# A change to a kernel

A Trainium2 kernel in raw Bass. Each change is traced through the code before it is run; then its result is given, and at the end why.

## The inputs

From the reference program:

~~~python
D_MODEL = 1024
BATCH = 1
SEQ = 1024
DEPTH = 1
CHUNK = 64
GDN_DK = 128
GDN_DV = 128
GDN_HEADS = D_MODEL // GDN_DV
GDN_QK_W = GDN_HEADS * GDN_DK
GDN_V_W = GDN_HEADS * GDN_DV
GDN_CONV = 4
GDN_CONV_W = 2 * GDN_QK_W + GDN_V_W
L2_EPS = 1e-6
RMS_EPS = 1e-6
SWA_HEAD_DIM = 64
SWA_Q_HEADS = D_MODEL // SWA_HEAD_DIM
SWA_KV_HEADS = 2
SWA_GROUP = SWA_Q_HEADS // SWA_KV_HEADS
SWA_Q_W = SWA_Q_HEADS * SWA_HEAD_DIM
SWA_KV_W = SWA_KV_HEADS * SWA_HEAD_DIM
WINDOW = 128
WIN_CHUNKS = WINDOW // CHUNK
N_BUCKETS = 32
MAX_DISTANCE = 128
PROJ_SIZES = (GDN_CONV_W, GDN_V_W, GDN_HEADS, GDN_HEADS, SWA_Q_W, SWA_KV_W, SWA_KV_W, D_MODEL, D_MODEL)
PROJ_WIDTH = sum(PROJ_SIZES)
N_GROUPS = 4
EXPERTS_PER_GROUP = 8
N_EXPERTS = N_GROUPS * EXPERTS_PER_GROUP
TOP_K = 2
EXPERT_FF = D_MODEL // 2
EXPERT_BLOCK = 256
LN_EPS = 1e-5
DEEPNORM_ALPHA = (2 * DEPTH) ** 0.25
DEEPNORM_BETA = (8 * DEPTH) ** -0.25
kernel_name = 'hybrid_gdn_swa_sink_hmoe_deepnorm_block'
~~~

The reference program's inputs, by name, type and shape:

~~~text
x: float32 [1, 1024, 1024]
c: float32 [1, 1024]
ln_in_g: float32 [1024]
ln_in_b: float32 [1024]
rel_bias: float32 [32, 16]
w_ada: float32 [1, 1024, 6144]
b_ada: float32 [1, 6144]
w_in: float32 [1, 1024, 7440]
conv_w: float32 [1, 4, 3072]
a_log: float32 [1, 8]
dt_bias: float32 [1, 8]
gdn_norm_w: float32 [1, 128]
sinks: float32 [1, 16]
w_out: float32 [1, 1024, 1024]
ln1_g: float32 [1, 1024]
ln1_b: float32 [1, 1024]
w_group: float32 [1, 1024, 4]
b_group: float32 [1, 4]
w_router: float32 [1, 1024, 32]
b_router: float32 [1, 32]
w_gate: float32 [1, 32, 1024, 512]
w_up: float32 [1, 32, 1024, 512]
w_down: float32 [1, 32, 512, 1024]
ln2_g: float32 [1, 1024]
ln2_b: float32 [1, 1024]
~~~

## The kernel

This version passes the check below. Parts that the changes do not touch are left out, as marked.

~~~python
from contextlib import ExitStack
import numpy as np
import concourse.bass as bass
from concourse import mybir
F32 = mybir.dt.float32
F16 = mybir.dt.float16
U32 = mybir.dt.uint32
I32 = mybir.dt.int32
ALU = mybir.AluOpType
ACT = mybir.ActivationFunctionType
X = mybir.AxisListType.X
P = 128
D = 1024
T = 1024
KC = D // P
TC = T // P
CHUNK = 64
H = 8
QH = 16
DH = 64
KEYS = 3 * CHUNK
# ... lines 22 to 27 left out
NB = 2 * T // P + E
# ... lines 29 to 38 left out
for _name, _w in (("ident", P), ("ones", P), ("cum", P), ("chunk_ones", P), ("half", 2 * P), ("ident_chunk", CHUNK), ("mask_t", CHUNK),
# ... lines 40 to 57 left out
def constants():
# ... lines 59 to 65 left out
    put("ones", np.ones((P, P)))
    put("cum", (same & (i <= j)) * 1.0)
    put("chunk_ones", same * 1.0)
    put("half", np.concatenate([(i < CHUNK) * np.ones((1, P)), (i >= CHUNK) * np.ones((1, P))], 1))
# ... lines 70 to 76 left out
    put("iota", j * np.ones((P, 1)))
    n = np.arange(2 * TC)[None, :]
    put("token", n // 2 * P + n % 2 * T + i + 1.0)
    put("fill", np.arange(8)[None, :] * 128.0 * np.ones((P, 1)))
# ... lines 81 to 101 left out
class Memory:
    def __init__(self, nc, ctx):
        self.nc, self.ctx, self.sems = nc, ctx, []
# ... lines 105 to 111 left out
    def sb(self, name, shape, dt=F32, ctx=None):
        return (ctx or self.ctx).enter_context(self.nc.sbuf_tensor(name, shape, dt))
    def const(self, name, rows=P):
        a, w = CONST[name]
        return self.table[0:rows, a:a + w]
# ... lines 117 to 120 left out
def prepare(nc, m, a):
    with ExitStack() as ctx:
# ... lines 123 to 127 left out
        ada_row = m.sb("ada_early_row", [1, 2 * D], ctx=ctx)
        part = m.sb("ada_early_partial", [P, 512], ctx=ctx)
# ... lines 130 to 139 left out
        vecs_t, vecs_ok, sig_ok, silu_ok, ada_mm, part_ok, row_ok, cols_mm = (m.sem(n) for n in (
            "vecs_transposed", "vecs_ready", "sig_c_ready", "silu_c_ready", "ada_summed", "ada_partial_ready", "ada_row_ready", "ada_columns"))
        var_ok, std_ok, z_ok, ada_ok, zt = m.sem("var_ready"), m.sem("std_ready"), m.sem("z_ready"), m.sem("ada_ready"), m.sem("z_transposed")
        u32_even, u32_odd, hi_ok, ut_ok = m.sem("u_float32_even"), m.sem("u_float32_odd"), m.sem("u_high_ready"), m.sem("ut_ready")
        dve_p = m.sem("dve_steps_prepare")
        ps = m.ps
# ... lines 146 to 151 left out
        def _(sp):
            sp.dma_start(m.table[:], a["table"]).then_inc(table_in, 16)
            sp.dma_start(vec_rows[:], a["vectors"]).then_inc(vecs_in, 16)
# ... lines 155 to 168 left out
        def _(pe):
            pe.wait_ge(table_in, 16)
            pe.wait_ge(vecs_in, 32)
            pe.transpose(ps[:, 0, 0:VEC_N], vec_rows[:], m.const("ident")[0:VEC_N, 0:VEC_N])
            pe.transpose(ps[:, 0, VEC_N:VEC_N + 96], conv_rows[:], m.const("ident")[0:96, 0:96]).then_inc(vecs_t, 1)
            pe.wait_ge(vecs_ok, 1)
            def ada(n):
# ... lines 176 to 179 left out
                else:
                    pe.wait_ge(part_ok, 1)
                    last = pe.matmul(ps[0:1, ROW[n], :], m.const("ones")[:, 0:1], part[:], start=True, stop=True)
                last.then_inc(ada_mm, 1)
            def columns(n):
                pe.wait_ge(row_ok, n + 1)
                for j in range(4 * n, 4 * n + 4):
                    last = pe.transpose(ps[:, 6, j:j + 1], ada_row[0:1, j * P:(j + 1) * P], m.const("ident")[0:1, 0:1])
                last.then_inc(cols_mm, 1)
            def turn(n):
# ... lines 190 to 192 left out
                for c in range(4):
                    last = pe.transpose(ps[:, 2 + n % 4, c * P:(c + 1) * P], x[:, 4 * half + c, k * P:(k + 1) * P], m.const("ident"))
# ... lines 195 to 210 left out
        def _(act):
# ... lines 212 to 215 left out
            for n in range(EARLY):
                act.wait_ge(ada_mm, n + 1)
                nc.scalar.copy(ada_row[:, n * 512:(n + 1) * 512], ps[0:1, ROW[n], :]).then_inc(row_ok, 1)
            act.wait_ge(ada_ok, 1)
# ... lines 220 to 233 left out
        def _(dve):
# ... lines 235 to 255 left out
            step(nc.vector.tensor_scalar(part[:], wada[:, EARLY - 1, 0, :], m.silu_c[:, 0:1], None, ALU.mult))
            for k in range(1, KC):
                step.settle()
                last = nc.vector.scalar_tensor_tensor(part[:], wada[:, EARLY - 1, k, :], m.silu_c[:, k:k + 1], part[:], ALU.mult, ALU.add)
# ... lines 260 to 270 left out
            nc.vector.tensor_tensor(m.mod[:, 1, :], m.mod[:, 1, :], ada[:, 0:KC], ALU.add).then_inc(ada_ok, 1)
            dve.wait_ge(ada_ok, 1)
# ... lines 273 to 284 left out
def attention(nc, m, a):
# ... lines 286 to 289 left out
    with ExitStack() as ctx:
# ... lines 291 to 311 left out
        ps, sinks = m.ps, m.small[:, 16:32]
# ... lines 313 to 318 left out
        def _(sp):
            sp.dma_start(rel[:], a["rel_bias"]).then_inc(rel_in, 16)
            for i in range(5):
# ... lines 322 to 326 left out
                else:
                    at = QB0 + (i - 1) * 2 * P
                    sp.dma_start(w_ring[:, i % 2, :, 0:2 * P], w[:, :, at:at + 2 * P]).then_inc(w_in[i % 2], 16)
# ... lines 330 to 336 left out
        def _(pe):
            def q_unit(n, first, end):
# ... lines 339 to 341 left out
                if first == 0:
# ... lines 343 to 345 left out
                    elif n in (4, 5):
                        pe.wait_ge(v_used, TC)
                    elif n >= 6:
# ... lines 349 to 355 left out
            def scores(t):
# ... lines 357 to 364 left out
                for pair in range(2):
                    j = 2 * qd + pair
                    for side, r in enumerate(side_rows):
# ... lines 368 to 370 left out
            def turn(t):
# ... lines 372 to 374 left out
                for h in range(4):
                    for s in range(2):
                        at = (h % 2) * 2 * P + s * P
                        last = pe.transpose(ps[:, 4 + h // 2, at:at + P], pr[:, t % 2, h, s * P:(s + 1) * P], m.const("ident"))
                last.then_inc(p_t, 1)
            def values(t):
# ... lines 381 to 384 left out
                for pair in range(2):
                    g = (2 * qd + pair) // 4
                    for s in range(2):
                        for side, r in enumerate(side_rows):
# ... lines 389 to 392 left out
            pe.matmul(ps[0:QH, 7, 0:320], rel[:], m.const("one_hot", BUCKETS), start=True, stop=True).then_inc(bias_mm, 1)
# ... lines 394 to 430 left out
        def _(act):
            def split_high(i):
# ... lines 433 to 435 left out
                elif i >= 3:
# ... lines 437 to 484 left out
        def _(dve):
            step = Steps(dve, dve_p)
            def split_low(i):
                dve.wait_ge(hi_ok, i + 1)
                n = WIDE if i == 0 else 2 * P
                nc.vector.scalar_tensor_tensor(w16[:, i % 2, 1, :, 0:n], w_ring[:, i % 2, :, 0:n], W_SCALE, w16[:, i % 2, 0, :, 0:n],
                                               ALU.mult, ALU.subtract).then_inc(lo_ok, 1)
            def mask(t):
                qd, c = place(t)
                dve.wait_ge(scores_mm, t + 1)
                if t >= 2:
                    dve.wait_ge(p_ok, t - 1)
                first = CHUNK if c == 0 else 0
                if c == 0:
                    step(nc.vector.memset(sp_[:, t % 2, :, 0:CHUNK], -BIG))
                for h in range(4):
                    at = (h // 2) * KEYS
                    last = nc.vector.tensor_tensor_reduce(out=sp_[:, t % 2, h, first:], in0=ps[:, h % 2, at + first:at + KEYS],
                                                          in1=bias[:, 4 * qd + h, first:], scale=1.0, scalar=-BIG, op0=ALU.add, op1=ALU.max,
                                                          accum_out=mx[:, t % 2, h:h + 1])
                last.then_inc(masked, 1)
                dve.wait_ge(masked, t + 1)
                step(nc.vector.scalar_tensor_tensor(neg_max[:, t % 2, :], mx[:, t % 2, :], -1.0, neg_sinks[:, 4 * qd:4 * qd + 4], ALU.mult, ALU.min))
                step.settle()
                nc.vector.tensor_tensor(sink_arg[:, t % 2, :], sinks[:, 4 * qd:4 * qd + 4], neg_max[:, t % 2, :], ALU.add).then_inc(max_ok, 1)
            def normalise(t):
                dve.wait_ge(exps, t + 1)
                r = rinv[:, t % 2, :]
                step(nc.vector.tensor_tensor(r, sums[:, t % 2, :], sink_exp[:, t % 2, :], ALU.add))
                step.settle()
                step(nc.vector.reciprocal(r, r))
                step.settle()
                if t >= 2:
                    dve.wait_ge(p_t, t - 1)
                nc.vector.tensor_tensor(pr[:, t % 2, :, CHUNK:CHUNK + KEYS], sp_[:, t % 2],
                                        r.rearrange("p (h o) -> p h o", o=1).to_broadcast([P, 4, KEYS]), ALU.mult).then_inc(p_ok, 1)
            def output(t):
                qd, c = place(t)
                dve.wait_ge(y_mm, t + 1)
                nc.vector.tensor_copy(m.yb[:, 2 * qd:2 * qd + 2, c * P:(c + 1) * P], ps[:, 6 + t % 2, 0:2 * P].rearrange("p (n q) -> p n q", n=2)
                                      ).then_inc(y_ok, 1)
            step(nc.vector.memset(kt[:, :, 0:CHUNK], 0.0))
            step(nc.vector.memset(vtok[:, 0, :], 0.0))
            step(nc.vector.memset(pr[:, :, :, 0:CHUNK], 0.0))
            step(nc.vector.tensor_scalar(neg_sinks[:], sinks, -1.0, None, ALU.mult))
            dve.wait_ge(bias_mm, 1)
            nc.vector.tensor_copy(rel_rows[:], ps[0:QH, 7, 0:320]).then_inc(bias_rows, 1)
            step.settle()
            dve.sem_inc(zeroed, 1)
            split_low(0)
            split_low(1)
            for c in range(TC):
                dve.wait_ge(v_mm, c + 1)
                nc.vector.tensor_scalar(vtok[:, c + 1, :], ps[:, 2 + c % 2, 0:P], 1.0 / W_SCALE, None, ALU.mult)
                nc.vector.tensor_scalar(m.ba[:, c, :], ps[:, 2 + c % 2, P:P + 16], 1.0 / W_SCALE, None, ALU.mult).then_inc(v_used, 1)
            split_low(2)
            split_low(3)
            dve.wait_ge(bias_in, 16)
            step(nc.vector.tensor_tensor(bias[:], bias[:], m.const("window").rearrange("p (o j) -> p o j", o=1).to_broadcast([P, QH, KEYS]), ALU.add))
            step.settle()
            for t in range(STEPS + 2):
                if t < STEPS:
                    mask(t)
                if 1 <= t <= STEPS:
                    normalise(t - 1)
                if t >= 2:
                    output(t - 2)
                if t == TC:
                    split_low(4)
def project(nc, m, a):
# ... lines 555 to 561 stand in the diff
        hi_ok, lo_ok = m.sem("w_qkv_high_ready"), m.sem("w_qkv_low_ready")
        raw = m.sb("conv_in", [P, 2, 4 + T], ctx=ctx)
        acc = m.sb("conv_out", [P, 2, T], ctx=ctx)
        silu = m.sb("qkv_silu", [P, 2, 2, T], ctx=ctx)
        sq = m.yb[:, 0:2, :]
        ssq = m.sb("k_square_sums", [1, T], ctx=ctx)
        wada = m.sb("w_ada_ring", [P, 2, KC, 512], ctx=ctx)
        part = m.sb("ada_partial_sums", [P, 2, 512], ctx=ctx)
        ada_row = m.sb("ada_row_piece", [1, 2, 512], ctx=ctx)
        rows = m.sb("ln_in_rows", [P, 2, D], ctx=ctx)
        z = m.sb("residual_half_tile", [P, 2, D // 2], ctx=ctx)
        sc = m.sb("softplus_steps", [P, 8, TC, H], ctx=ctx)
        ea = m.sb("exp_a_log", [P, H], ctx=ctx)
        ssq_rows = m.sb("k_square_sums_rows", [TC * H, P], ctx=ctx)
        gc_rows = m.sb("gc_rows", [TC * H, 2, P], ctx=ctx)
        inv = m.sb("k_inverse_norms", [P, 2, TC, H], ctx=ctx)
        eps = m.sb("norm_eps", [P, 1], ctx=ctx)
        tab, egl = m.tab, m.egl
        G, GC, NBETA, EKD, BG, BETA = range(6)
        ssq_in, ssq_t, root_ok, xa, beta_ok, ea_ok, y_ok, g_ok, sums_mm, exp_ok, tab_ok, gc_t, gc_row_ok, gc_out, eps_ok = (m.sem("scalars_" + n) for n in (
            "square_sums_in", "square_sums_turned", "roots", "softplus_arguments", "beta", "exp_a", "softplus_exps", "decays", "decay_sums", "exps",
            "decays_summed", "decays_turned", "decay_rows", "decay_rows_stored", "eps"))
        rows_in, z_in, z_ok, z_out = m.sem("ln_in_rows_in"), [m.sem("z_in0"), m.sem("z_in1")], m.sem("residual_ready"), [m.sem("residual_stored0"), m.sem("residual_stored1")]
        z_view = m.z_dram.rearrange("(c p) d -> p c d", p=P)
        res_view = m.res_dram.rearrange("(c p) d -> p c d", p=P)
        w_in = [m.sem("w_qkv_in0"), m.sem("w_qkv_in1")]
        mm, copied, tap_ok, conv_ok, silu_ok, sq_ok, ssq_mm, ssq_ok, zeroed, dve_p = (m.sem(n) for n in (
            "qkv_summed", "qkv_copied", "first_tap_ready", "conv_ready", "qkv_silu_ready", "squares_ready", "square_sums", "square_sums_ready",
            "project_zeroed", "dve_steps_project"))
        ada_in, part_ok, ada_mm, ada_ok = [m.sem("ada_late_in0"), m.sem("ada_late_in1")], m.sem("ada_late_partial"), m.sem("ada_late_summed"), m.sem("ada_late_row")
# ... lines 592 to 597 stand in the diff
        ada_flat = m.ada_dram.rearrange("(o r) d -> o (r d)", o=1)
        block = ctx.enter_context(nc.Block())
        @block.sync
        def _(sp):
            def load(p):
                if p >= 2:
                    sp.wait_ge(lo_ok, p - 1)
                sp.dma_start(w_ring[:, p % 2], w[:, :, p * 2 * P:(p + 1) * 2 * P]).then_inc(w_in[p % 2], 16)
            def load_ada(n):
                if n >= 2:
                    sp.wait_ge(part_ok, n - 1)
                    sp.wait_ge(ada_out[n % 2], 16 * (n // 2))
                at = 2 * D + n * 512
                sp.dma_start(wada[:, n % 2], w_ada[:, :, at:at + 512]).then_inc(ada_in[n % 2], 16)
                sp.dma_start(ada_row[:, n % 2, :], a["vectors"][8 + at // P:12 + at // P].rearrange("(o a) b -> o (a b)", o=1)).then_inc(ada_in[n % 2], 16)
            def load_z(c):
                for h in range(2):
                    if c >= 1:
                        sp.wait_ge(z_out[h], 16 * c)
                    sp.dma_start(z[:, h, :], z_view[:, c, h * 512:h * 512 + 512]).then_inc(z_in[h], 16)
            load(0)
            load(1)
            load_ada(0)
            sp.dma_start(rows[:, 0, :], a["ln_in_g"].rearrange("(o d) -> o d", o=1).to_broadcast([P, D])).then_inc(rows_in, 16)
            sp.dma_start(rows[:, 1, :], a["ln_in_b"].rearrange("(o d) -> o d", o=1).to_broadcast([P, D])).then_inc(rows_in, 16)
            load_z(0)
            sp.dma_start(m.yb_dram.rearrange("n p t -> p n t"), m.yb[:]).then_inc(yb_out, 16)
# ... lines 625 to 631 stand in the diff
                    load_z(p - 3)
            load_ada(7)
            sp.wait_ge(yb_out, 16)
        @block.tensor
        def _(pe):
            def products(p):
                pe.wait_ge(lo_ok, p + 1)
                for b in range(2):
                    if p >= 1:
                        pe.wait_ge(copied, p * 2 + b - 1)
                    for half in range(2):
                        for n in range(3 * KC):
                            k, (i, j) = n // 3, PASSES[n % 3]
                            last = pe.matmul(ps[:, 2 * b + half, :], w16[:, p % 2, i, k, b * P:(b + 1) * P],
                                             m.u[:, j, k, half * 512:half * 512 + 512], start=(n == 0), stop=(n == 3 * KC - 1))
                    last.then_inc(mm, 1)
            def extras(p):
                if p in KEYED:
                    n = p - KEYED[0]
                    pe.wait_ge(sq_ok, n + 1)
                    pe.wait_ge(ssq_ok, 2 * n) if n >= 1 else pe.wait_ge(ada_ok, 4)
                    for b in range(2):
                        for half in range(2):
# ... lines 655 to 668 stand in the diff
                        last = pe.matmul(ps[:, 7, n * 64:(n + 1) * 64], lhs, tab[:, :, G, :], start=True, stop=True)
                    last.then_inc(sums_mm, 1)
                if p == 9:
                    pe.wait_ge(tab_ok, 1)
                    pe.transpose(ps[0:TC * H, 5, 0:P], sc[:, 3].rearrange("p c h -> p (c h)"), m.const("ident")).then_inc(gc_t, 1)
                    pe.wait_ge(ssq_in, 16)
                    pe.transpose(ps[:, 6, 0:TC * H], ssq_rows[:], m.const("ident")[0:TC * H, 0:TC * H]).then_inc(ssq_t, 1)
            for p in range(PAIRS):
                products(p)
                if p >= 1:
                    extras(p - 1)
            extras(PAIRS - 1)
        @block.scalar
        def _(act):
            act.wait_ge(zeroed, 1)
            def split_high(p):
                act.wait_ge(w_in[p % 2], (p // 2 + 1) * 16)
                if p >= 2:
                    act.wait_ge(mm, p * 2 - 2)
                nc.scalar.activation(w16[:, p % 2, 0], w_ring[:, p % 2], ACT.Identity, scale=W_SCALE).then_inc(hi_ok, 1)
            def copy_out(p):
                for b in range(2):
                    act.wait_ge(mm, p * 2 + b + 1)
                    if p >= 1:
                        act.wait_ge(conv_ok, p * 2 + b - 1)
                    nc.scalar.activation(raw[:, b, 4:].rearrange("p (h t) -> p h t", h=2), ps[:, 2 * b:2 * b + 2, :],
                                         ACT.Identity, scale=1.0 / W_SCALE).then_inc(copied, 1)
                    act.wait_ge(copied, p * 2 + b + 1)
                    if p >= 1:
                        act.wait_ge(silu_ok, p * 2 + b - 1)
                    n = p * 2 + b
                    nc.scalar.activation(acc[:, b, :], raw[:, b, 4:4 + T], ACT.Identity, scale=conv[:, 3, n:n + 1]).then_inc(tap_ok, 1)
            def silus(p):
                for b in range(2):
                    act.wait_ge(conv_ok, p * 2 + b + 1)
                    if p >= 2:
                        act.wait_ge(stored[p % 2][b], p // 2 * 16)
                    nc.scalar.activation(silu[:, p % 2, b, :], acc[:, b, :], ACT.Silu).then_inc(silu_ok, 1)
                if p in KEYED:
                    act.wait_ge(silu_ok, p * 2 + 2)
                    if p == KEYED[0]:
                        act.wait_ge(yb_out, 16)
                    else:
                        act.wait_ge(ssq_mm, p - KEYED[0])
                    nc.scalar.activation(sq, silu[:, p % 2], ACT.Square).then_inc(sq_ok, 1)
            def sums(p):
                n = p - KEYED[0]
                act.wait_ge(ssq_mm, n + 1)
                for b in range(2):
                    if 2 * n + b >= 1:
                        act.wait_ge(ssq_out[1 - b], (n + b) * 16)
                    nc.scalar.activation(ssq[:].rearrange("p (h t) -> p h t", h=2), ps[0:1, 4 + 2 * b:6 + 2 * b, :], ACT.Identity
                                         ).then_inc(ssq_ok, 1)
            split_high(0)
            split_high(1)
            for p in range(PAIRS):
                if 1 <= p < PAIRS - 1:
                    split_high(p + 1)
                copy_out(p)
                if p - 1 in KEYED:
                    sums(p - 1)
                silus(p)
                if p == 5:
                    nc.scalar.activation(tab[:, :, BETA, :], m.ba[:, :, 0:H], ACT.Sigmoid).then_inc(beta_ok, 1)
                    nc.scalar.activation(ea[:], m.small[:, 0:H], ACT.Exp).then_inc(ea_ok, 1)
                if p == 6:
                    act.wait_ge(xa, 2)
                    nc.scalar.activation(sc[:, 2], sc[:, 1], ACT.Exp, scale=-1.0).then_inc(y_ok, 1)
                if p == 10:
# ... lines 738 to 742 left out
                    nc.scalar.activation(egl[:].rearrange("p s c h -> p (s c h)"), ps[:, 7, 128:256], ACT.Exp).then_inc(exp_ok, 1)
# ... lines 744 to 747 left out
        def _(dve):
# ... lines 749 to 759 left out
                    dve.wait_ge(tap_ok, n + 1)
                    for t in range(3):
                        last = nc.vector.scalar_tensor_tensor(acc[:, b, :], raw[:, b, 1 + t:1 + t + T], conv[:, t, n:n + 1],
                                                              acc[:, b, :], ALU.mult, ALU.add)
                        if t < 2:
                            step(last)
                            step.settle()
                    last.then_inc(conv_ok, 1)
            def partial(n):
                to = part[:, n % 2, :]
                dve.wait_ge(ada_in[n % 2], (n // 2 + 1) * 32)
                if n >= 2:
                    dve.wait_ge(ada_mm, n - 1)
                step(nc.vector.tensor_scalar(to, wada[:, n % 2, 0, :], m.silu_c[:, 0:1], None, ALU.mult))
                for k in range(1, KC):
                    step.settle()
                    last = nc.vector.scalar_tensor_tensor(to, wada[:, n % 2, k, :], m.silu_c[:, k:k + 1], to, ALU.mult, ALU.add)
                    if k < KC - 1:
                        step(last)
                last.then_inc(part_ok, 1)
            def softplus_arguments():
                nc.vector.tensor_tensor(sc[:, 0], m.ba[:, :, H:], m.small[:, 8:16].rearrange("p (o h) -> p o h", o=1).to_broadcast([P, TC, H]),
                                        ALU.add).then_inc(xa, 1)
                dve.wait_ge(xa, 1)
                nc.vector.scalar_tensor_tensor(sc[:, 1], sc[:, 0], -1.0, sc[:, 0], ALU.mult, ALU.max).then_inc(xa, 1)
            def log_decays():
                dve.wait_ge(y_ok, 1)
                step(nc.vector.tensor_scalar(sc[:, 3], sc[:, 2], 2.0, None, ALU.add))
                step.settle()
                step(nc.vector.reciprocal(sc[:, 3], sc[:, 3]))
                step.settle()
                step(nc.vector.tensor_tensor(sc[:, 3], sc[:, 3], sc[:, 2], ALU.mult))
                step.settle()
                step(nc.vector.tensor_tensor(sc[:, 4], sc[:, 3], sc[:, 3], ALU.mult))
                step.settle()
                step(nc.vector.tensor_scalar(sc[:, 5], sc[:, 4], 1.0 / 17, None, ALU.mult))
                for n in range(15, 1, -2):
                    step.settle()
                    step(nc.vector.scalar_tensor_tensor(sc[:, 5], sc[:, 5], 1.0 / n, sc[:, 4], ALU.add, ALU.mult))
                step.settle()
                step(nc.vector.scalar_tensor_tensor(sc[:, 5], sc[:, 5], 1.0, sc[:, 3], ALU.add, ALU.mult))
                step(nc.vector.tensor_scalar(sc[:, 0], sc[:, 0], 0.0, 0.5, ALU.max, ALU.mult))
                step.settle()
                step(nc.vector.tensor_tensor(sc[:, 0], sc[:, 0], sc[:, 5], ALU.add))
                dve.wait_ge(ea_ok, 1)
                step(nc.vector.tensor_scalar(ea[:], ea[:], -2.0, None, ALU.mult))
                step.settle()
                nc.vector.tensor_tensor(tab[:, :, G, :], sc[:, 0], ea[:].rearrange("p (o h) -> p o h", o=1).to_broadcast([P, TC, H]),
                                        ALU.mult).then_inc(g_ok, 1)
            def decay_sums():
                dve.wait_ge(sums_mm, 1)
                sums = ps[:, 7, 0:128].rearrange("p (n c h) -> p n c h", n=2, c=TC)
                step(nc.vector.tensor_copy(tab[:, :, GC, :], sums[:, 0]))
                step(nc.vector.tensor_copy(sc[:, 3], sums[:, 0]))
                step.settle()
                nc.vector.tensor_tensor(sc[:, 7], sums[:, 1], tab[:, :, GC, :], ALU.subtract).then_inc(tab_ok, 1)
            def key_scalars():
                dve.wait_ge(root_ok, 1)
                step(nc.vector.reciprocal(inv[:, 0], inv[:, 0]))
                step.settle()
                dve.wait_ge(beta_ok, 1)
                step(nc.vector.tensor_tensor(tab[:, :, BETA, :], tab[:, :, BETA, :], inv[:, 0], ALU.mult))
                step.settle()
                step(nc.vector.tensor_tensor(inv[:, 1], tab[:, :, BETA, :], inv[:, 0], ALU.mult))
                step.settle()
                dve.wait_ge(exp_ok, 1)
                step(nc.vector.tensor_tensor(tab[:, :, BG, :], inv[:, 1], sc[:, 6], ALU.mult))
                step(nc.vector.tensor_scalar(tab[:, :, NBETA, :], inv[:, 1], -1.0, None, ALU.mult))
# ... lines 828 to 834 stand in the diff
                    step(nc.vector.tensor_scalar(rows[:], rows[:], ALPHA, None, ALU.mult))
                    step.settle()
                for h in range(2):
                    dve.wait_ge(z_in[h], 16 * (c + 1))
                    step(nc.vector.tensor_tensor(z[:, h, :], z[:, h, :], rows[:, 0, h * 512:h * 512 + 512], ALU.mult))
                    step.settle()
                    nc.vector.tensor_tensor(z[:, h, :], z[:, h, :], rows[:, 1, h * 512:h * 512 + 512], ALU.add).then_inc(z_ok, 1)
            split_low(0)
            split_low(1)
            for p in range(PAIRS):
# ... lines 845 to 858 stand in the diff
                if p == 7:
# ... lines 860 to 866 stand in the diff
                if 2 <= p < 2 + TC:
                    for h in range(2):
                        pool.wait_ge(z_ok, 2 * (p - 2) + h + 1)
                        pool.dma_start(res_view[:, p - 2, h * 512:h * 512 + 512], z[:, h, :]).then_inc(z_out[h], 16)
                if p - 1 in KEYED:
                    for b in range(2):
                        n = (p - 1 - KEYED[0]) * 2 + b
                        pool.wait_ge(ssq_ok, n + 1)
                        pool.dma_start(m.ssq_dram[n:n + 1, :], ssq[:]).then_inc(ssq_out[b], 16)
                if p == 9:
                    for b in range(2):
                        pool.wait_ge(ssq_out[b], 64)
                    pool.dma_start(ssq_rows[:], m.ssq_dram.rearrange("h (c p) -> (h c) p", p=P)).then_inc(ssq_in, 16)
                if p == 11:
                    pool.wait_ge(gc_row_ok, 1)
                    pool.dma_start(m.gc_dram, gc_rows[:]).then_inc(gc_out, 16)
                for b in range(2):
# ... lines 884 to 897 stand in the diff
                pool.wait_ge(ada_out[b], 16 * LATE // 2)
                pool.wait_ge(ssq_out[b], 16 * 4)
                pool.wait_ge(z_out[b], 16 * TC)
def delta_rule(nc, m, a):
    with ExitStack() as ctx:
        tiles = m.sb("qkv_tile", [P, 2, 24, P], ctx=ctx)
        gb = m.sb("decay_rows", [P, 2, H, CHUNK], ctx=ctx)
        eg = m.sb("exp_gc", [P, 2, H, P], ctx=ctx)
        wide = lambda name: m.sb(name, [P, H, P], ctx=ctx)
        chunked = lambda name: m.sb(name, [P, H, CHUNK], ctx=ctx)
        xs, ds_, dt_, ln = chunked("decay_steps"), chunked("decay_s"), chunked("decay_t"), chunked("minus_lower")
        cm, at = m.sb("level_parts", [P, 2, H, CHUNK], ctx=ctx), m.sb("attention_t", [P, 2, H, CHUNK], ctx=ctx)
        t_, tt, nsb, ttb, ttw = chunked("inverse"), chunked("inverse_t"), chunked("level_product"), chunked("inverse_t_beta"), chunked("inverse_t_gc")
        vt, kt, kd, u, vn = wide("v_rows"), wide("k_rows"), wide("k_decayed"), wide("u_rows"), wide("v_new")
        s_, sg, orow = wide("state"), wide("state_decayed"), wide("output_rows")
        wq = m.sb("w_and_q", [P, 2, H, P], ctx=ctx)
        tab, egl = m.tab, m.egl
        G, GC, NBETA, EKD, BG, BETA = range(6)
        sems = {n: m.sem("delta_" + n) for n in (
            "x_ok ds_ok dt_ok scaled_ok kk_mm qk_mm "
            "ln_ok cm_ok t0_ok tt_mm tt0_ok n_mm n_ok x_mm tt_ok t_ok at_ok tok_mm v_ok k_ok kd_ok ttb_ok ttw_ok u_mm u_ok w_mm w_ok "
            "qg_ok sg_ok v_mm vn_ok dstate_mm s_ok o_mm o_row_ok o_t o_ok dve").split()}
        S = lambda name: sems[name]
        qkv_in, gb_in, eg_in = ([m.sem(f"delta_{n}_in{side}") for side in range(2)] for n in ("qkv", "gb", "eg"))
        v_in = [m.sem(f"delta_v_in{side}") for side in range(2)]
        ps = m.ps
        rows = [slice(0, CHUNK), slice(CHUNK, P)]
        ps4 = lambda b: ps[:, b, :].rearrange("p (h t) -> p h t", h=4)
        ps8 = lambda b: ps[:, b, :].rearrange("p (h t) -> p h t", h=H)
        part4 = lambda b, half: ps[:, b, half * 256:half * 256 + 256].rearrange("p (h t) -> p h t", h=4)
        heads = lambda g: slice(4 * g, 4 * g + 4)
        at8 = lambda h: slice(h * CHUNK, (h + 1) * CHUNK)
        at4 = lambda h, half=0: slice(half * 256 + (h % 4) * CHUNK, half * 256 + (h % 4 + 1) * CHUNK)
        wide4 = lambda h: slice((h % 4) * P, (h % 4 + 1) * P)
        qkv = m.qkv_dram.rearrange("n p t -> p n t")
        gc_view = m.gc_dram.rearrange("(c h) x t -> c h x t", c=TC)
        col = lambda c, j, hs=slice(0, H): tab[:, c, j, hs].rearrange("p (h o) -> p h o", o=1)
        scalars = lambda c, j, n: col(c, j).to_broadcast([P, H, n])
        over = lambda name, k=0: m.const(name)[:, k * CHUNK:(k + 1) * CHUNK].rearrange("p (o t) -> p o t", o=1).to_broadcast([P, H, CHUNK])
        LAST = TC - 1
        block = ctx.enter_context(nc.Block())
        @block.sync
        def _(sp):
            def load_qkv(c):
                if c >= 2:
                    sp.wait_ge(S("tok_mm"), 2 * (c - 1))
                    sp.wait_ge(S("qg_ok"), c - 1)
                sp.dma_start(tiles[:, c % 2, 0:2 * H], qkv[:, 0:2 * H, c * P:(c + 1) * P]).then_inc(qkv_in[c % 2], 16)
                sp.dma_start(tiles[:, c % 2, 2 * H:], qkv[:, 2 * H:, c * P:(c + 1) * P]).then_inc(v_in[c % 2], 16)
            def load_decays(c):
                if c >= 2:
                    sp.wait_ge(S("x_ok"), c - 1)
                    sp.wait_ge(S("qg_ok"), c - 1)
                for s in range(2):
                    sp.dma_start(gb[rows[s], c % 2], gc_view[c:c + 1, :, 0, rows[s]].to_broadcast([CHUNK, H, CHUNK])).then_inc(gb_in[c % 2], 16)
                sp.dma_start(eg[:, c % 2], gc_view[c:c + 1, :, 1, :].to_broadcast([P, H, P])).then_inc(eg_in[c % 2], 16)
            load_decays(0)
            load_qkv(0)
            load_decays(1)
            load_qkv(1)
            for c in range(2, TC):
                load_decays(c)
                load_qkv(c)
        @block.tensor
        def _(pe):
            def similarities(c):
                side = c % 2
                pe.wait_ge(qkv_in[side], (c // 2 + 1) * 16)
# ... lines 966 to 973 left out
            def solutions(c):
# ... lines 975 to 983 left out
                for h in range(H):
                    for s, r in enumerate(rows):
                        last = pe.matmul(ps[:, 6 + s, at8(h)], kt[r, h, :], ttw[r, h, :], start=True, stop=True)
                last.then_inc(S("w_mm"), 1)
            def turn(c):
# ... lines 989 to 991 left out
                for g in range(2):
                    for h in range(4 * g, 4 * g + 4):
                        for r in rows:
                            last = pe.matmul(ps[r, g, at4(h)], t_[r, h, :], m.const("ident_chunk")[r, :], start=True, stop=True)
# ... lines 996 to 1022 left out
            def value_rows(c):
# ... lines 1024 to 1026 left out
                for h in range(H):
                    last = pe.transpose(ps[:, 4 + h // 4, wide4(h)], tiles[:, c % 2, 16 + h, :], m.const("ident"))
                last.then_inc(S("tok_mm"), 1)
            def key_rows(c):
                if c >= 1:
                    pe.wait_ge(S("o_ok"), c)
                for h in range(H):
                    last = pe.transpose(ps[:, 6 + h // 4, wide4(h)], tiles[:, c % 2, 8 + h, :], m.const("ident"))
                last.then_inc(S("tok_mm"), 1)
            def turn_output(c):
                pe.wait_ge(S("o_row_ok"), c * 2 + 2)
                for h in range(H):
                    last = pe.transpose(ps[:, 6 + h // 4, wide4(h)], orow[:, h, :], m.const("ident"))
# ... lines 1040 to 1051 left out
            def write_state(c, s):
# ... lines 1053 to 1060 left out
                for h in range(H):
                    last = pe.matmul(ps[rows[1 - s], 4 + 2 * s + h // 4, wide4(h)], at[r, c % 2, h, :], vn[r, h, :], start=False, stop=True,
# ... lines 1063 to 1092 left out
        def _(act):
# ... lines 1094 to 1114 left out
            def token_rows(c):
                for n, (dst, b, signal) in enumerate(((vt, 4, "v_ok"), (kt, 6, "k_ok"))):
# ... lines 1117 to 1153 left out
        def _(dve):
# ... lines 1155 to 1165 left out
            def part(c, k):
# ... lines 1167 to 1169 left out
            def lower(c):
# ... lines 1171 to 1177 left out
                part(c, 1)
# ... lines 1179 to 1182 left out
                nc.vector.tensor_tensor(at[:, c % 2], ps8(3), dt_[:], ALU.mult).then_inc(S("at_ok"), 1)
            def level(c, k):
                if k < LEVELS - 1:
                    if k == 1:
                        dve.wait_ge(S("t0_ok"), c + 1)
                    part(c, k + 1)
# ... lines 1189 to 1241 left out
        def _(pool):
# ... lines 1243 to 1246 left out
            def queries(c):
# ... lines 1248 to 1251 left out
                for s, r in enumerate(rows):
# ... lines 1253 to 1260 left out
def merge(nc, m, a):
    with ExitStack() as ctx:
# ... lines 1263 to 1269 left out
        part = m.sb("merged_part", [P, T], ctx=ctx)
# ... lines 1271 to 1278 left out
        ps = m.ps
# ... lines 1280 to 1282 left out
        merged = lambda n, part: m.o[:, bass.ds(n, 1), :].bitcast(F16).rearrange("p o t -> p (o t)")[:, part * T:(part + 1) * T]
# ... lines 1284 to 1289 left out
        def _(sp):
            def load(n, side):
                for j, first in enumerate((Z0, GA0, GB0)):
# ... lines 1293 to 1309 left out
        def _(pe):
            def norms(n):
# ... lines 1312 to 1314 left out
                for half in range(2):
                    last = pe.matmul(ps[:, 6 + half, :], m.const("ones"), sq[:, 0, half * 512:half * 512 + 512], start=True, stop=True)
# ... lines 1317 to 1381 left out
        def _(dve):
# ... lines 1383 to 1394 left out
            def gated(n, side, i):
# ... lines 1396 to 1402 left out
                nc.vector.tensor_tensor(halves(part[:]), ps2(0), halves(sig[:, 0, :]), ALU.mult).then_inc(used, 1)
                dve.wait_ge(used, n + 1)
                step(nc.vector.scalar_tensor_tensor(part[:], part[:], norm_w[:, 0:1], head(n), ALU.mult, ALU.mult))
# ... lines 1406 to 1409 left out
                step(nc.vector.tensor_tensor(part[:], part[:], sig[:, 1, :], ALU.mult))
                step.settle()
                step(nc.vector.tensor_tensor(part[:], part[:], yb[:, side, :], ALU.add))
                step.settle()
                step(nc.vector.tensor_copy(merged(n, 0), part[:]))
                step.settle()
                nc.vector.tensor_tensor(merged(n, 1), part[:], merged(n, 0), ALU.subtract).then_inc(merged_ok, 1)
# ... lines 1417 to 1436 left out
def mix(nc, m, a):
    with ExitStack() as ctx:
# ... lines 1439 to 1442 left out
        part = m.sb("mix_gated", [P, D], ctx=ctx)
# ... lines 1444 to 1459 left out
        ps = m.ps
# ... lines 1461 to 1484 left out
        def _(pe):
# ... lines 1486 to 1494 left out
            def turn(c):
# ... lines 1496 to 1498 left out
                for k in range(KC):
                    last = pe.transpose(ps[:, 4 + k // 4, (k % 4) * P:(k % 4 + 1) * P], un[:, c % 2, k * P:(k + 1) * P], m.const("ident"))
# ... lines 1501 to 1529 left out
        def _(dve):
# ... lines 1531 to 1541 left out
            for c in range(TC):
                zc, uc = z[:, c % 2, :], un[:, c % 2, :]
                dve.wait_ge(mm, c + 1)
                nc.vector.scalar_tensor_tensor(part[:].rearrange("p (h t) -> p h t", h=2), ps[:, 2 * (c % 2):2 * (c % 2) + 2, :], 1.0 / W_SCALE,
# ... lines 1546 to 1548 left out
                nc.vector.tensor_tensor(part[:], zc, part[:], ALU.add).then_inc(z_free, 1)
                dve.wait_ge(z_free, c + 1)
                for s in range(2):
                    step(nc.vector.bn_stats(stats[:, s, :], part[:, s * 512:(s + 1) * 512]))
# ... lines 1553 to 1557 left out
                nc.vector.tensor_scalar(m.z1[:, c, :], part[:], mv[:, 0:1], rstd[:, 0:1], ALU.subtract, ALU.mult).then_inc(z1_ok, 1)
# ... lines 1559 to 1573 left out
def route(nc, m, a):
    with ExitStack() as ctx:
# ... lines 1576 to 1589 left out
        row = m.sb("block_starts", [P, NB], ctx=ctx)
# ... lines 1591 to 1601 left out
        ps = m.ps
        gl, el = m.logits[:, :, 0:GROUPS], m.logits[:, :, GROUPS:]
        iota = m.const("iota")
# ... lines 1605 to 1617 left out
        def _(pe):
            pe.wait_ge(ok, 1)
            pe.matmul(ps[:, 0, 0:TC * E], m.const("before"), e32[:, 5], start=True, stop=False)
            pe.matmul(ps[:, 0, 0:TC * E], m.const("ones"), pre[:, 0:TC, :], start=False, stop=True)
            pe.matmul(ps[:, 1, 0:E], m.const("ones"), pre[:, TC, :], start=True, stop=True).then_inc(rank_mm, 1)
# ... lines 1623 to 1627 left out
        def _(act):
            nc.scalar.activation(m.ident[:], m.const("ident"), ACT.Identity)
            nc.scalar.activation(m.ident16[:], m.const("ident"), ACT.Identity)
# ... lines 1631 to 1635 left out
        def _(dve):
# ... lines 1637 to 1672 left out
            then(tt(cmp8[:], b3(cnt[:], 8), over(m.const("fill"), E), ALU.is_gt))
# ... lines 1674 to 1695 left out
            then(ts(row[:], iota[:, 0:NB], float(P), float(P), ALU.mult, ALU.add))
            then(tt(cmpb[:], b3(dst_f, NB), over(row[:], 2 * TC), ALU.is_ge))
# ... lines 1698 to 1708 left out
            for n in range(2 * TC):
# ... lines 1710 to 1712 left out
                ts(rhs[:, n % 4, 0, :], iota[:, 0:NB], blk_f[:, n:n + 1], m.const("token")[:, n:n + 1], ALU.is_equal, ALU.mult)
# ... lines 1714 to 1732 left out
def experts(nc, m, a):
    HALF = KC // 2
    with ExitStack() as ctx:
# ... lines 1736 to 1738 left out
        row = m.sb("slot_row_now", [P, 2], U32, ctx=ctx)
# ... lines 1740 to 1752 left out
        ps = m.ps
# ... lines 1754 to 1758 left out
        def split(kind, part, q):
            if kind == "down":
                return wd16[:, part, 2 * q:2 * q + 2, :].rearrange("p k n -> p (k n)")
            return w16[:, KINDS.index(kind), part, q * HALF:(q + 1) * HALF, :].rearrange("p k n -> p (k n)")
# ... lines 1763 to 1803 left out
        def _(pool):
# ... lines 1805 to 1814 left out
            def store(i, s):
# ... lines 1816 to 1820 left out
                nc.gpsimd.tensor_copy(row[:, s:s + 1], m.slot_row[:, bass.ds(n, 1)]).then_inc(S("row_ready"), 1)
# ... lines 1822 to 1824 left out
                pool.indirect_dma_start(m.y_dram, bass.IndirectOffsetOnAxis(ap=row[:, s:s + 1], axis=0), y[:, s, :], None,
# ... lines 1826 to 1840 left out
        def _(pe):
            def turn_x(i, s):
# ... lines 1843 to 1847 left out
                for part in range(2):
                    for k in range(KC):
                        g, j = k // HALF, k % HALF
                        last = pe.transpose(half16(part)[:, k * P:(k + 1) * P], xg[:, s, part, g * 512 + j:(g + 1) * 512:HALF], m.ident16[:])
                last.then_inc(S("x_turned"), 1)
            def product(j, i, s):
# ... lines 1854 to 1859 left out
                for q in range(2):
                    pe.wait_ge(lo_ok[KINDS[j] + str(q)], n + 1)
                    for k in range(q * HALF, (q + 1) * HALF):
                        for t, (wp, xp) in enumerate(PASSES):
# ... lines 1864 to 1866 left out
            def turn_h(i, s):
# ... lines 1868 to 1870 left out
                for part in range(2):
                    for k in range(FF // P):
                        g, j = k // 2, k % 2
                        last = pe.transpose(half16(GU[s])[:, (part * 4 + k) * P:(part * 4 + k + 1) * P],
                                            h16[:, s, part, g * 256 + j:(g + 1) * 256:2], m.ident16[:])
                last.then_inc(S("hidden_turned"), 1)
            def down(i, s):
# ... lines 1878 to 1883 left out
                for q in range(2):
                    pe.wait_ge(lo_ok["down" + str(q)], n + 1)
                    for half in range(2):
                        for k in range(2 * q, 2 * q + 2):
                            for t, (wp, hp) in enumerate(PASSES):
# ... lines 1889 to 2041 left out
        ps = m.ps
# ... lines 2043 to 2119 left out
def build(nc, a, out):
    with ExitStack() as ctx:
        m = Memory(nc, ctx)
        m.ps = ctx.enter_context(nc.psum_tensor("ps", [P, 8, 512], F32))
# ... lines 2124 to 2134 left out
        m.ada_dram = nc.dram_tensor("ada_scratch", (6, D), F32, kind="Internal").ap()
# ... lines 2136 to 2174 left out
def kernel(**inputs):
# ... lines 2176 to 2180 left out
    arrays["vectors"] = np.concatenate([f[k].reshape(-1, P) for k in ("c", "b_ada", "ln_in_g", "ln_in_b", "ln1_g",
# ... lines 2182 to 2192 left out
~~~

## The check

Each version is built for the chip and then run in the instruction-level simulator with its race detector on. The run must end, and the outputs must be finite and agree with the reference within bounds. A version can fail by a data race, a semaphore race, a deadlock, NaN or inf, wrong values, a read of memory that it has not written, or a refusal by the build. The simulator fills memory that was never written with NaN and refuses most reads of bytes that still belong to an earlier tile.

## Change 1, to the kernel above

~~~diff
--- before.py
+++ after.py
@@ -555,7 +555,7 @@
     PAIRS = 12
     KEYED = range(4, 8)
     LATE = 8
-    ADA_AT = {p: n for n, p in enumerate((0, 1, 2, 3, 8, 9, 10, 11))}
+    ADA_AT = {0: (0,), 1: (1,), 2: (2,), 3: (3,), 8: (4,), 9: (5,), 10: (6, 7)}
     with ExitStack() as ctx:
         w_ring = m.sb("w_qkv_ring", [P, 2, KC, 2 * P], ctx=ctx)
         w16 = m.sb("w_qkv_split", [P, 2, 2, KC, 2 * P], F16, ctx=ctx)
@@ -592,6 +592,7 @@
         stored = [[m.sem(f"qkv_stored{side}{b}") for b in range(2)] for side in range(2)]
         ada_out, ssq_out, yb_out = [m.sem("ada_late_stored0"), m.sem("ada_late_stored1")], [m.sem("square_sums_stored0"), m.sem("square_sums_stored1")], m.sem("attention_stored")
         ps = m.ps
+        ada_bank = lambda n: 7 if n == LATE - 1 else 4
         w = a["w_in"][0].rearrange("(k p) n -> p k n", p=P)
         w_ada = a["w_ada"][0].rearrange("(k p) n -> p k n", p=P)
         conv = m.vecs[:, VEC_N:].rearrange("p (t n) -> p t n", t=4)
@@ -625,7 +626,7 @@
             load_ada(1)
             for p in range(2, PAIRS):
                 load(p)
-                n = {4: 2, 5: 3, 6: None, 9: 4, 10: 5, 11: 6}.get(p)
+                n = {4: 2, 5: 3, 6: 4, 7: 5, 11: 6}.get(p)
                 if n is not None:
                     load_ada(n)
                 if 4 <= p < 11:
@@ -655,14 +656,15 @@
                             last = pe.matmul(ps[0:1, 4 + 2 * b + half, :], m.const("ones")[:, 0:1], sq[:, b, half * 512:half * 512 + 512],
                                              start=True, stop=True)
                     last.then_inc(ssq_mm, 1)
-                if p in ADA_AT:
-                    n = ADA_AT[p]
+                for n in ADA_AT.get(p, ()):
                     pe.wait_ge(part_ok, n + 1)
-                    if n >= 1:
+                    if n == LATE - 1:
+                        pe.wait_ge(exp_ok, 1)
+                    elif n >= 1:
                         pe.wait_ge(ada_ok, n)
                     if n == 4:
                         pe.wait_ge(ssq_ok, 8)
-                    pe.matmul(ps[0:1, 4, :], m.const("ones")[:, 0:1], part[:, n % 2, :], start=True, stop=True).then_inc(ada_mm, 1)
+                    pe.matmul(ps[0:1, ada_bank(n), :], m.const("ones")[:, 0:1], part[:, n % 2, :], start=True, stop=True).then_inc(ada_mm, 1)
                 if p == 8:
                     pe.wait_ge(g_ok, 1)
                     for n, lhs in enumerate((m.const("cum"), m.const("chunk_ones"), m.const("half")[:, 0:P], m.const("half")[:, P:])):
@@ -828,7 +830,7 @@
                 step.settle()
             def row(n):
                 dve.wait_ge(ada_mm, n + 1)
-                nc.vector.tensor_tensor(ada_row[:, n % 2, :], ps[0:1, 4, :], ada_row[:, n % 2, :], ALU.add).then_inc(ada_ok, 1)
+                nc.vector.tensor_tensor(ada_row[:, n % 2, :], ps[0:1, ada_bank(n), :], ada_row[:, n % 2, :], ALU.add).then_inc(ada_ok, 1)
             def residual(c):
                 if c == 0:
                     dve.wait_ge(rows_in, 32)
@@ -845,14 +847,16 @@
                 if 1 <= p < PAIRS - 1:
                     split_low(p + 1)
                 if p in ADA_AT:
-                    partial(ADA_AT[p])
+                    partial(ADA_AT[p][0])
                 if 2 <= p < 2 + TC:
                     residual(p - 2)
                 if p == 11:
                     key_scalars()
                 convolve(p)
-                if p - 1 in ADA_AT:
-                    row(ADA_AT[p - 1])
+                if p == 10:
+                    partial(LATE - 1)
+                for n in ADA_AT.get(p - 1, ()):
+                    row(n)
                 if p == 5:
                     nc.vector.memset(eps[:], NORM_EPS).then_inc(eps_ok, 1)
                     softplus_arguments()
@@ -860,7 +864,6 @@
                     log_decays()
                 if p == 9:
                     decay_sums()
-            row(LATE - 1)
         @block.gpsimd
         def _(pool):
             for p in range(PAIRS):
@@ -884,14 +887,10 @@
                     n = p * 2 + b
                     pool.wait_ge(silu_ok, n + 1)
                     pool.dma_start(m.qkv_dram[n], silu[:, p % 2, b, :]).then_inc(stored[p % 2][b], 16)
-                if p - 1 in ADA_AT:
-                    n = ADA_AT[p - 1]
+                for n in ADA_AT.get(p - 1, ()):
                     pool.wait_ge(ada_ok, n + 1)
                     pool.dma_start(ada_flat[:, 2 * D + n * 512:2 * D + (n + 1) * 512], ada_row[:, n % 2, :]).then_inc(ada_out[n % 2], 16)
             pool.wait_ge(gc_out, 16)
-            n = LATE - 1
-            pool.wait_ge(ada_ok, LATE)
-            pool.dma_start(ada_flat[:, 2 * D + n * 512:2 * D + (n + 1) * 512], ada_row[:, n % 2, :]).then_inc(ada_out[n % 2], 16)
             for b in range(2):
                 pool.wait_ge(stored[0][b], 8 * PAIRS)
                 pool.wait_ge(stored[1][b], 8 * PAIRS)
~~~

### Trace

1. The diff, hunk by hunk.
- `ADA_AT` becomes tuples: 0..3 carry items 0..3, 8 carries 4, 9 carries 5, 10 carries 6 and 7. Key 11 disappears.
- `ada_bank(n)` gives PSUM bank 7 for n=7, else bank 4.
- SP table: load_ada(4) at p=6, load_ada(5) at p=7, load_ada(6) at p=11. load_ada(7) stays after the loop. Touches `wada`, `ada_row`, `ada_in`.
- PE `extras`: loop over the items. n=7 waits `exp_ok` 1 in place of `ada_ok` and writes bank 7.
- DVE `row(n)` reads `ada_bank(n)`.
- DVE loop: `partial` of the first item, then `convolve(p)`, then `partial(7)` at p=10, then the rows of p-1.
- The trailing `row(LATE - 1)` is removed.
- Pool: loop over items of p-1. The trailing store of item 7 with its `ada_ok` wait is removed.

2. Item counts. Rows run at DVE p=1..4 for 0..3, p=9 for 4, p=10 for 5, p=11 for 6 and 7. That is eight `ada_ok` increments. Pool stores follow the same keys: ada_out[0] gets 0,2,4,6 and ada_out[1] gets 1,3,5,7, each 64. The final waits `16 * LATE // 2` = 64 agree, so the removed tail leaves no item unstored on paper.

3. Early load, item 4. SP at p=6 issues load(6), which waits `lo_ok` 5, given by split_low(4) at DVE p=3. load_ada(4) waits `part_ok` 3 and ada_out[0] 32. partial(2) is at DVE p=2, and row(2) is at DVE p=3 with its Pool store at Pool p=3. Does anything before those need SP p=6? residual(1) at DVE p=3 needs load_z(1), issued at SP p=4. Nothing later is needed. The wada slot 0 reader, partial(2), is covered by `part_ok` 3; the ada_row slot 0 reader, store 2, by ada_out[0] 32.

4. Early load, item 5. SP p=7 waits `lo_ok` 6 (DVE p=4), `part_ok` 4 (DVE p=3) and ada_out[1] 32. The last needs row(3) at DVE p=4 and Pool p=4. residual(2) at DVE p=4 needs load_z(2) from SP p=5. The later load_z(4) at SP p=7 waits for residual(3) at DVE p=5, whose z came from load_z(3) at SP p=6. This part advances.

5. Load of item 6. At SP p=11, load(11) waits `lo_ok` 10 from DVE p=8. load_ada(6) waits `part_ok` 5 and ada_out[0] 48. row(4) stands at DVE p=9 and Pool p=9 stores it. partial(6) is at DVE p=10 and waits ada_in[0] of (6//2+1)*32 = 128, from four loads of 32. All producers precede it. Its `ada_mm` wait is 5, from `extras(8)`. split_low(11), first at DVE p=10, has its weights from load(11), issued before load_ada(6).

6. Bank 7 for item 7. Could the write `ps[0:1, 7, :]` meet a reader of the decay sums? DVE readers end in the instruction that increments `tab_ok`, after a settle. PE waits `tab_ok` 1 in `extras(9)`, earlier on its queue. The ScalarE read `ps[:, 7, 128:256]` carries `.then_inc(exp_ok, 1)`, and PE waits for it. ScalarE lines 738-742 are left out; any read there is earlier on a queue the Trainium skill calls strict FIFO. The bank is free on the printed lines.

7. Does waiting for `exp_ok` close a cycle by itself? ScalarE reaches it at p=10 after `silus(10)`, which waits `conv_ok` 22 from convolve(10). DVE places convolve(10) before `partial(LATE - 1)`, so that wait can be met. key_scalars at DVE p=11 waits `exp_ok` too, which does not depend on item 7.

8. PE for item 5. `extras(9)` waits `part_ok` 6 (DVE p=9) and `ada_ok` 5 (row(4), DVE p=9), then issues the matmul with `ada_mm` 6. This comes before its `tab_ok` wait. So partial(7)'s wait on `ada_mm` of n-1 = 6 is met, even though row(5) has not run.

9. Is partial(7)'s other wait met? `dve.wait_ge(ada_in[n % 2], (n // 2 + 1) * 32)` is ada_in[1] ≥ 128. Loads 1, 3 and 5 give 96. The remaining 32 come only from load_ada(7), on SP after the loop. It runs `sp.wait_ge(part_ok, 6)`, met, and `sp.wait_ge(ada_out[n % 2], 16 * (n // 2))`, which is ada_out[1] ≥ 48. Stores 1 and 3 give 32, so store 5 must complete.

10. Who issues store 5? Pool at p=10, since p-1=9 gives (5,), after `pool.wait_ge(ada_ok, n + 1)` = 6. Rows 0..4 have given 5. The sixth comes from row(5), in DVE's p=10 trip. Its order there is:
- partial(6)
- convolve(10)
- `if p == 10: partial(LATE - 1)`
- `for n in ADA_AT.get(p - 1, ()): row(n)` with n=5

row(5) therefore stands behind partial(7) on the same engine, and a wait holds that queue.

11. The circle is complete: DVE at ada_in[1] ≥ 128 (value 96) waits for SP. SP at ada_out[1] ≥ 48 (value 32) waits for Pool. Pool at `ada_ok` ≥ 6 (value 5) waits for DVE. Both DMAs of load_ada(7) sit after the SP wait, so neither half arrives. No other instruction printed increments these semaphores. In the earlier order partial(7) ran at p=11, after row(5) at p=10, so its load could be released.

12. Remaining places. PE item 7 has no `ada_ok` wait, but uses its own bank, and `part_ok` 8 orders the part slot. `part[:, 1]` reuse is covered by `ada_mm` 6. In `extras(10)`, item 6 waits `ada_ok` 6 before writing bank 4, so row(5) has read it. ada_row slot 1 still depends on the wait that takes part in the circle. No new operand is illegal: PE writes PSUM, and DVE reads one PSUM input at partition 0 and one SBUF input.

13. Weighing. The circle of steps 9 to 11 depends on no timing; every schedule reaches it in trip p=10. Nothing found before that point races or reads unwritten memory. The forecast is a hang in project, with DVE, SP and Pool waiting on each other.

Verdict before the run: it deadlocks (chance of passing: 2 in 100).

### Result

The version deadlocked.

~~~text
DeadlockException: Deadlock detected!
simulate(): machine quiescent with 9 timeline(s) still parked — deadlock:
  Core 0: PL waits for DVE, DVE waits for SP, SP waits for PL.
  The program has branches, so an instruction said to be still to come may never run.
  Core 0: PL is stuck at I-5145 (DMACopy, kernel.py:892): ada_late_row (Sem195) is 5 and must be >= 6. DVE I-5008 (TensorTensor, kernel.py:833) would add 1, but comes 9 instructions after I-4991, where DVE is stuck; 2 more instructions would add to it.
  Core 0: DVE is stuck at I-4991 (EventSemaphore, just before kernel.py:775): ada_late_in1 (Sem192) is 96 and must be >= 128. SP I-3048 (DMACopy, kernel.py:612) would add 16, but SP is stuck at it; 1 more instruction would add to it.
  Core 0: SP is stuck at I-3048 (DMACopy, kernel.py:612): ada_late_stored1 (Sem201) is 32 and must be >= 48. PL I-5145 (DMACopy, kernel.py:892) would add 16, but PL is stuck at it; 1 more instruction would add to it.
  Core 0: ACT is stuck at I-4580 (EventSemaphore, just before kernel.py:708): conv_ready (Sem184) is 22 and must be >= 23. DVE I-5026 (TensorScalarPtr, kernel.py:764) would add 1, but comes 20 instructions after I-4991, where DVE is stuck; 1 more instruction would add to it.
  Core 0: PE is stuck at I-4292 (Matmult, kernel.py:667): ada_late_row (Sem195) is 5 and must be >= 6. DVE I-5008 (TensorTensor, kernel.py:833) would add 1, but comes 9 instructions after I-4991, where DVE is stuck; 2 more instructions would add to it.
~~~

## Trying a fix

Steps 9 to 11 found it: DVE's `ada_late_in1` 96 of 128, SP's `ada_late_stored1` 32 of 48 and Pool's `ada_late_row` 5 of 6 are that circle. ACT and PE only wait behind DVE. `row(5)` must precede `partial(LATE - 1)`.

~~~diff
--- before.py
+++ after.py
@@ -854,8 +854,8 @@
                     key_scalars()
                 convolve(p)
+                for n in ADA_AT.get(p - 1, ()):
+                    row(n)
                 if p == 10:
                     partial(LATE - 1)
-                for n in ADA_AT.get(p - 1, ()):
-                    row(n)
                 if p == 5:
                     nc.vector.memset(eps[:], NORM_EPS).then_inc(eps_ok, 1)
~~~

`row(5)` needs only `ada_mm` 6, which `extras(9)` gives without item 7. It raises `ada_ok` to 6, Pool stores item 5, and SP may issue `load_ada(7)`, which brings `ada_in[1]` to 128. Items 6 and 7 then meet in `extras(10)` and trip 11, with every count unchanged. The remaining risk is the left-out ScalarE lines around `exp_ok` and bank 7, which the hang kept from being tested; it looks small. Chance of passing: 93 in 100.

The patched version passed the check.

The run confirms the cure, though not on a chip (not run there). All items keep their trips and item 7 keeps bank 7; given up is only partial(7)'s place ahead of row(5) in trip p=10. The forecast's "which the hang kept from being tested" is wrong for the left-out ScalarE lines before `exp_ok`: ACT had reached `silus(11)`, past them. Item 7's use of bank 7 was untested until this run.

## Why change 1 failed

A blocking wait holds the later instructions of its engine, so an instruction that the wait depends on, even through two other engines, must not stand behind it. The SP wait for the earlier store of a slot also stands in the first passing kernel. There partial(7) ran at p=11, after row(5) at p=10, and that order protected it. A chip would hang too (not run), since the hang page of the Trainium skill lists unsatisfiable semaphore waits as a cause.

The trace in hindsight. The forecast was right. Step 10 decided it, with steps 9 and 11, and the run of the patched version bears them out. Step 6 rested partly on the left-out ScalarE lines and said so. Step 7 rested on them without saying so, for any further wait before `exp_ok`; ACT stuck in the p=11 work shows that it got past that point. In step 3, "Nothing later is needed" overlooks `load_ada(3)`: partial(3) stands ahead of row(2) in DVE trip p=3 and needs that load, which SP issues at p=5, after the p=4 that the step names. The load still comes before p=6, so the answer of the step holds. Where PE stopped, in extras(10), confirms step 8: extras(9) finished before row(5) ran. The trace named no second fault, and the patched version met none.

To carry over. When work is moved earlier on one engine past an instruction it used to follow, trace each of its waits back through the other engines' queues, the buffer-reuse wait of the load included, and check that none needs the instruction now behind it.
